# A change to a kernel

A Trainium2 kernel in raw Bass. Each change is traced through the code before it is run; then its result is given, and at the end why.

## The inputs

From the reference program:

~~~python
D_MODEL = 1024
BATCH = 1
SEQ = 512
DEPTH = 2
MLA_HEADS = 6
MLA_Q_RANK = 384
MLA_KV_RANK = 256
MLA_NOPE = 64
MLA_ROPE = 32
MLA_QK = MLA_NOPE + MLA_ROPE
MLA_V = 64
DIFF_HEADS = 4
DIFF_QK = 64
DIFF_V = 2 * DIFF_QK
GQA_HEADS = 6
GQA_KV_HEADS = 2
GQA_GROUP = GQA_HEADS // GQA_KV_HEADS
GQA_DIM = 64
GRID_W = 64
Q_BLOCK = 128
ROPE_THETA = 10000.0
EPS = 1e-6
FFN_HIDDEN = -(-(8 * D_MODEL) // (3 * 256)) * 256
IN_SIZES = [
    MLA_Q_RANK, MLA_KV_RANK, MLA_ROPE,
    DIFF_HEADS * 2 * DIFF_QK, DIFF_HEADS * 2 * DIFF_QK, DIFF_HEADS * DIFF_V,
    GQA_HEADS * GQA_DIM, GQA_KV_HEADS * GQA_DIM, GQA_KV_HEADS * GQA_DIM,
]
IN_WIDTH = sum(IN_SIZES)
IN_OFFSETS = [int(v) for v in np.cumsum(IN_SIZES)[:-1]]
MIX_WIDTH = MLA_HEADS * MLA_V + DIFF_HEADS * DIFF_V + GQA_HEADS * GQA_DIM
DEPTH_2 = 1
CTX_LEN = 256
CHUNK = 64
GLA_HEADS = 4
GLA_DK = D_MODEL // 2
GLA_DV = D_MODEL
GLA_DK_HEAD = GLA_DK // GLA_HEADS
GLA_DV_HEAD = GLA_DV // GLA_HEADS
GLA_RANK = 16
def setup_inputs(seed=0):
    out = dict(first_inputs(seed))
    for name, value in second_inputs(seed + 1).items():
        if name != "x":
            out[name + "_2"] = value
    return out
def setup_inputs(seed=0):
    import zlib
    import numpy as np
    out = dict(_drawn_inputs(seed))
    spreads = {}
    factors = {'mla_q_norm': 8.0,
     'mla_kv_norm': 5.486,
     'mla_q_gain': 8.0,
     'mla_k_gain': 8.0,
     'gqa_q_gain': 8.0,
     'gqa_k_gain': 8.0,
     'mlstm_conv_w_2': 7.554,
     'mlstm_conv_b_2': 8.0,
     'mlstm_norm_g_2': 3.428}
    for name, (base, spread) in spreads.items():
        noise = np.random.default_rng([zlib.crc32(name.encode()), seed]).standard_normal(out[name].shape)
        drawn = base * np.exp(spread * noise) if base else spread * noise
        out[name] = jnp.asarray(drawn.astype(out[name].dtype))
    for name, factor in factors.items():
        out[name] = (out[name] * factor).astype(out[name].dtype)
    return out
~~~

## The kernel

This version passes the check below. Parts that the changes do not touch are left out, as marked.

~~~python
import numpy as np
from itertools import chain
from contextlib import ExitStack
import concourse.bass as bass
from concourse import mybir
F32 = mybir.dt.float32
ALU = mybir.AluOpType
ACT = mybir.ActivationFunctionType
AX = mybir.AxisListType
D, S, L, P = 1024, 512, 2, 128
KT, TT = D // P, S // P
EPS = 1e-6
AH, AR, AC, AN, AQK, AV = 6, 384, 256, 64, 96, 64
# ... lines 14 to 21 left out
NH2, DK, DV = 4, 128, 256
# ... lines 23 to 31 left out
class Program:
    def __init__(self, engine, chain=None):
        self.e, self.chain, self.seen = engine, chain, {}
    def more(self, sem, k=1):
        self.seen[sem] = self.seen.get(sem, 0) + k
        self.e.wait_ge(sem, self.seen[sem])
    def do(self, ins, sem=None):
        sem = sem or self.chain
        ins.then_inc(sem, 1)
        self.more(sem)
    def also(self, sem):
        self.e.sem_inc(sem, 1)
    def release(self, sem):
        self.also(sem)
# ... lines 46 to 54 left out
    def take(self, engine):
        self.n += 1
        engine.wait_ge(self.filled, self.n)
        return self.banks[(self.n - 1) % len(self.banks)]
def build(nc, A, out):
    ctx = ExitStack()
    with ctx:
        def sb(name, shape, dt=F32):
            return ctx.enter_context(nc.sbuf_tensor(name, shape, dt))
        def sem(name):
            return ctx.enter_context(nc.semaphore(name))
# ... lines 66 to 142 left out
        T = R[:, 0:4608].rearrange("p (t c) -> p t c", t=TT)
# ... lines 144 to 158 left out
        TA = U[:, :, :].rearrange("p a c -> p (a c)")[:, 0:TT * 1152].rearrange("p (t c) -> p t c", t=TT)
# ... lines 160 to 197 left out
        def items_needed(p_):
            return max(ITEMS.index(item) for q_k in pair_items(p_) for item in q_k) + 1
# ... lines 200 to 205 left out
        def head(h):
            o = 8192 + (h % 2) * HB
            return (R[:, o:o + 512], R[:, o + 512:o + 1280],
                    R[:, o + 1280:o + 2822].rearrange("p (a c) -> p a c", a=6),
                    R[:, o + 2822:o + 3846].rearrange("p (a c) -> p a c", a=2))
# ... lines 211 to 243 left out
        raw = R[:, m_at:m_at + 1286]
# ... lines 245 to 288 left out
        PT = [PTb, SQ[:, :, 0:512]]
        ADA = [(m, 0) for m in range(16)] + [(m, 1) for m in range(16)] + [(m, 0) for m in range(16, 48)]
        ADA_FIRST, N_ADA = 5, len(ADA) // L
        const_in = sem("const_in")
        fg_in = [sem(f"fg_in{l}") for l in range(L)]
        x_in = [sem("x_in0"), sem("x_in1")]
        w_in = [sem(f"w_in{i}") for i in range(NSLOT)]
        read_by = []
        a_full, a_free = sem("a_full"), sem("a_free")
        d_full, d_free = sem("d_full"), sem("d_free")
        act_step, dve_step, pool_step = sem("act_step"), sem("dve_step"), sem("pool_step")
        setup = sem("setup")
# ... lines 301 to 306 stand in the diff
        sums_full, spread_full, inv_copied = sem("sums_full"), sem("spread_full"), sem("inv_copied")
        token_inv_ready, lat_eps_ready = sem("token_inv_ready"), sem("lat_eps_ready")
        gate_full, gate_scaled = sem("gate_full"), sem("gate_scaled")
        wo_in = sem("wo_in")
        root_ready = sem("root_ready")
        xn_ready = sem("xn_ready")
        x_ready = sem("x_ready")
        c_ready = sem("c_ready")
        csq_ready = sem("csq_ready")
        hsq_ready, hsq_used = sem("hsq_ready"), sem("hsq_used")
        ss_ready, rt_ready = sem("ss_ready"), sem("rt_ready")
        inv_ready = sem("inv_ready")
# ... lines 319 to 346 left out
        og_ready, og_root, og_normed, y_ready = sem("og_ready"), sem("og_root"), sem("og_normed"), sem("y_ready")
        head_in = sem("head_in")
        gr_ready, gr_abs, gr_min, gr_ln, rows_ready, rows_exp = [sem(n) for n in ("gr_ready", "gr_abs", "gr_min", "gr_ln", "rows_ready", "rows_exp")]
        emc_ready, u_permuted = sem("emc_ready"), sem("u_permuted")
        raw_ready, conv_ready, mqk_ready = sem("raw_ready"), sem("conv_ready"), sem("mqk_ready")
# ... lines 352 to 365 left out
        before = []
# ... lines 367 to 390 left out
        def layer_pieces(l):
            w = A["w_in"][l]
            for _, a, n in W_IN:
# ... lines 394 to 407 left out
        SECOND = ([(name, h) for h in range(NH2) for name in ("qk", "v", "gate")]
                  + [("v", NH2), ("gate", NH2), ("qk", NH2)]
                  + [(name, h) for h in range(NH2 + 1, 2 * NH2) for name in ("qk", "v", "gate")])
        N_PROJ = len(SECOND)
        SECOND += [("branch", m) for m in range(KT)] + [("out", j) for j in range(4)]
        PLACE = [j % 2 for j in range(N_PROJ)] + [(0, 2, 3)[j % 3] for j in range(KT + 4)]
        def place_parts(i, raw_at=None, n=256):
            if i < 2:
                return slot(i, KT, n), *piece_parts(i, n)
            at_ = LATE_AT + (i - 2) * SLOT
            a, b = [slice(o, o + KT * n) for o in (at_, at_ + SLOT // 2)]
            return [t.rearrange("p (k c) -> p k c", k=KT) for t in (R[:, a], R_parts[:, b], R_parts[:, a])]
# ... lines 420 to 422 left out
        def second_dmas(j):
            (name, h), w = SECOND[j], A["w_in_2"][0]
            dst = place_parts(PLACE[j])[0]
            if name == "branch":
                return [(dst[:, :, n * P:(n + 1) * P], cols(w, O_BR + n * D + h * P, O_BR + n * D + (h + 1) * P)) for n in range(2)]
            if name == "out":
                return [(dst, cols(A["w_out_2"][0], h * 256, (h + 1) * 256))]
            o, h = (O_GLA, O_ML)[h // NH2], h % NH2
            if name == "qk":
                return [(dst[:, :, n * DK:(n + 1) * DK], cols(w, o[n] + h * DK, o[n] + (h + 1) * DK)) for n in range(2)]
            n = 2 if name == "v" else 3
            return [(dst, cols(w, o[n] + h * DV, o[n] + (h + 1) * DV))]
        read_second, branch_read = [None] * len(SECOND), []
        def branch_raw(m, n):
            return slot(1, KT, P, m % 2 * (SLOT // 2) + n * KT * P)
        PROJECTIONS = [("q", 0), ("k", 1), ("k", 0)] + [("v", t) for t in range(6)] + [("gate", 0), ("gate", 1)]
# ... lines 439 to 443 left out
        def norm_rope_A(pg, e, l, t, tmp):
            for j in range(2):
                Tq = TA[:, t, j * 576:(j + 1) * 576].rearrange("p (h d) -> p h d", h=AH)
                pg.do(e.tensor_tensor(Tq, Tq, bc(rsA[:, t, j * 6:(j + 1) * 6], AQK, 2), ALU.mult))
                pg.do(e.tensor_tensor(Tq, Tq, bc(gA[:, l, j, :], AH, 1), ALU.mult))
# ... lines 449 to 453 left out
                pg.do(e.tensor_tensor(ta, r, bc(ropeA[:, t, 0, :], AH, 1), ALU.mult))
                pg.do(e.tensor_tensor(tb, sw, sin, ALU.mult))
                pg.do(e.tensor_tensor(r, ta, tb.rearrange("p h s d -> p h (s d)"), ALU.add),
                      aT_ready if j == 1 else None)
        def rotate(*args):
            for _ in rotation(*args):
# ... lines 460 to 487 left out
        gla_squares, mlstm_squares = R[:, g_at + 3584:g_at + 3840], kdm[:, 0:DV]
        POOL_TILES = 4
        def permute(pg, e, k, scratch):
            for part in (x_high(k), u_low(k)):
                pg.do(e.tensor_copy(scratch.rearrange("p (c r) -> p c r", r=8), part.bitcast(F32).rearrange("p (r c) -> p c r", c=64)))
                pg.do(e.tensor_copy(part, scratch))
        def finish_act(act, ap, ab, f):
            ysb = R[:, 14208:14208 + TT * D].rearrange("p (t c) -> p t c", t=TT)
            for t in range(TT):
                for half in range(2):
                    bank = ab.take(act)
                    ap.do(f(ysb[:, t, half * 512:(half + 1) * 512], bank[:, :], ACT.Copy), a_free)
# ... lines 500 to 502 left out
        def _(pool):
            pg = Program(pool, pool_step)
# ... lines 505 to 549 left out
            def low_part(l, j):
                n_ = W_IN[j][2]
                i = piece_landed(l, j)[0]
                high, low = piece_parts(i, n_)
                pg.more(piece_high)
                pg.do(nc.gpsimd.tensor_tensor(low, slot(i, KT, n_), high.bitcast(F32), ALU.subtract), piece_low)
            def weigh(l, p_):
                a = l * N_PAIR + p_
                r = 2 * (a % 8)
                pg.more(sums_inverted)
                pg.do(nc.gpsimd.tensor_tensor(PX[a % 4], PX[a % 4], bc(rinv[:, r:r + 2], S, 2), ALU.mult), weighted)
            def output_norm(l, t):
                o = O[:, t, :].rearrange("p (h d) -> p h d", h=BH)
                pg.do(nc.gpsimd.tensor_tensor(o, o, bc(ssO[:, t, :], BV, 2), ALU.mult))
                pg.do(nc.gpsimd.tensor_tensor(o, o, bc(gO[:, l, :], BH, 1), ALU.mult), o_ready)
            def fold_squares():
                pg.more(sq_ready)
                for k in range(1, KT - 1):
                    pg.more(sq_ready)
                    pg.do(nc.gpsimd.tensor_tensor(xn[:, 0, :], xn[:, 0, :], xn[:, k, :], ALU.add), folded)
                pg.seen[sq_ready] += 1
            def first_low(l):
                g = l * NF
                pool.wait_ge(wh_ready, g + 1)
                pg.do(nc.gpsimd.tensor_tensor(wL[:, g % 2, :], raws[:, g % 2, :], wH[:, g % 2, :].bitcast(F32), ALU.subtract),
                      first_wl_ready)
            def conditioning(l):
                pool.wait_ge(cs_ready, 1)
                for a in range(l * N_ADA, (l + 1) * N_ADA):
# ... lines 579 to 581 left out
                    pg.do(nc.gpsimd.tensor_tensor(w_, w_, bc(cvec[:, :, ADA[a][1]], P, 2), ALU.mult))
                    for n_ in (4, 2, 1):
                        pg.do(nc.gpsimd.tensor_tensor(w[:, 0:n_ * P], w[:, 0:n_ * P], w[:, n_ * P:2 * n_ * P], ALU.add),
# ... lines 585 to 588 left out
            pg.seen[piece_high] = 1
            between = [tables, lambda: head_gains(0), lambda: head_gains(1), vectors, lambda: feature_gains(1)]
            for l in range(L):
                for j in range(len(W_IN)):
# ... lines 593 to 596 left out
                    if j == 8:
                        pg.more(gqa_inv_ready)
                    if j >= 9:
                        rotate(pg, nc.gpsimd, j - 9, Tg, rsG, gtmp, 8, GD, gG, ropeG, gT_ready, l, 6, True)
                rotate(pg, nc.gpsimd, 3, Tg, rsG, gtmp, 8, GD, gG, ropeG, gT_ready, l, 6, True)
# ... lines 602 to 604 left out
                pg.more(inv_ready)
                for t in range(TT):
                    norm_rope_A(pg, nc.gpsimd, l, t, ptmp)
                for p_ in range(N_DIFF, N_PAIR):
                    weigh(l, p_)
                    if p_ in OUTPUT_NORM_AT:
                        if p_ == OUTPUT_NORM_AT[0]:
                            pg.more(diff_inv_ready)
                        output_norm(l, OUTPUT_NORM_AT.index(p_))
                conditioning(l)
            pg.more(x_ready, KT * 2 * L)
            pool.dma_start(tribias, A["c_tribias"]).then_inc(tab_in, 16)
            pool.dma_start(tri, A["c_tri"]).then_inc(tab_in, 16)
            pool.dma_start(pick, A["c_pick"]).then_inc(tab_in, 16)
# ... lines 619 to 631 stand in the diff
                raw_, high, low = small_parts(at_, n_)
                pg.do(nc.gpsimd.tensor_copy(high, raw_))
                pg.do(nc.gpsimd.tensor_tensor(low, raw_, high.bitcast(F32), ALU.subtract), done)
            pool.wait_ge(wl_ready, L * NF)
            split_piece(0)
            split_small(lr_in, LR_AT, 2 * RANK, lr_split)
            for j in range(1, 4):
                split_piece(j)
            split_small(gates_in, GATES_AT, 16, gates_split)
            for j in range(4, SECOND.index(("gate", NH2))):
                split_piece(j)
            pool.wait_ge(head_in, NH2)
            for k in range(POOL_TILES):
                permute(pg, nc.gpsimd, k, ptile)
            pg.also(u_permuted)
            for j in range(SECOND.index(("gate", NH2)), len(SECOND)):
                split_piece(j)
            pg.seen[sq_ready] = 2 * L * KT
            pg.seen[folded] = 2 * L * (KT - 2)
# ... lines 651 to 654 left out
        def _(pe):
            pp = Program(pe)
            ab, db = Banks(A_BANKS, a_full, a_free), Banks(DB_RING, d_full, d_free)
# ... lines 658 to 672 left out
            def run(steps):
                for _ in steps:
# ... lines 675 to 724 left out
            def part_transposes(l, item, released):
                nonlocal item_at
                n = ITEMS.index(item)
# ... lines 728 to 730 left out
                for t in range(TT):
                    if item[0] == "m":
                        at_ = h * AQK + (AH * AQK if item[1] == "k" else 0)
                        v_ = TA[:, t, at_:at_ + AQK]
                    elif item[0] == "d":
                        v_ = T[:, t, (512 if item[1] == "k" else 0) + h * P:][:, 0:P]
                    else:
                        v_ = Tg[:, t, h * P:(h + 1) * P]
                    ins = nc.tensor.transpose(bank[0:item_rows(item), t * P:(t + 1) * P], v_, ident[:, :])
# ... lines 740 to 742 left out
            def attend(l):
# ... lines 744 to 747 left out
                def beside(p_):
                    for item in BESIDE.get(p_, ()):
                        n = ITEMS.index(item)
# ... lines 751 to 824 left out
                released[id(A_BANKS[0])] = released[id(A_BANKS[1])] = (a_free, ab.n)
                for p_ in range(N_PAIR + 4):
# ... lines 827 to 833 left out
                    if p_ in DIFF_OUTPUTS_AT:
                        diff_outputs(DIFF_OUTPUTS_AT.index(p_))
# ... lines 836 to 839 left out
            def layer(l):
# ... lines 841 to 843 left out
                for what, a, n in W_IN:
                    i = weights()
                    pp.more(piece_low)
                    high, low = piece_parts(i, n)
# ... lines 848 to 857 left out
                    def by_token(c, width):
                        for t in range(TT):
                            three(ab.fill(pe)[:, 0:width],
                                  lambda k: x_tokens(k, t),
                                  lambda k: [p_[:, k, c:c + width] for p_ in (high, low)])
                            if l > 0 and a == c1 and t == 0:
                                stream_sums(l)
                    if what == "latent":
                        for m in range(n // P):
                            three(halves(ab.fill(pe)[:, :]), lambda k: [p_[:, k, m * P:(m + 1) * P] for p_ in (high, low)],
                                  lambda k: [halves(x_high(k)), x_low(k) if k < KT // 2 else halves(x_low(k))])
                        if n % P:
                            m = n // P * P
                            three(halves(ab.fill(pe)[0:RD, :]), lambda k: [p_[:, k, m:m + RD] for p_ in (high, low)],
# ... lines 872 to 876 left out
                    if what == "latent" and n % P:
                        square_sum(0, 3, lambda k: QK[:, k, :], csq_ready, PTb[:, 0, :])
                        square_sum(3, 5, lambda k: QK[:, k, :], csq_ready, PTb[:, 1, :])
                        pe.wait_ge(a_free, rope_taken)
# ... lines 881 to 921 left out
            def ffn(l):
                before.append(len(read_by))
                if l < L:
                    pe.wait_ge(a_free, ab.n)
# ... lines 926 to 943 left out
                for q in range(NF):
# ... lines 945 to 947 left out
                    elif q == 0:
# ... lines 949 to 984 left out
                elif l == L:
# ... lines 986 to 990 left out
            pe.wait_ge(a_free, ab.n)
# ... lines 992 to 1011 left out
            def small(at_, n):
                _, high, low = small_parts(at_, n)
                return lambda k: (high[:, k, :], low[:, k, :])
            def piece_columns(j, a, n):
                _, high, low = place_parts(PLACE[j])
                return lambda k: (high[:, k, a:a + n], low[:, k, a:a + n])
# ... lines 1018 to 1028 left out
            def projections(h):
                def steps(name, m=0):
                    j = SECOND.index(("qk" if name in "qk" else name, h))
                    pe.wait_ge(piece_split, j + 1)
                    bank = ab.fill(pe)
                    if name == "v":
                        f_, t = (XcP, m) if m < CT else (XP, m - CT)
                        o, a, b = bank[:, 0:DV], lambda k: [x[:, t * P:(t + 1) * P] for x in f_(k)], piece_columns(j, 0, DV)
# ... lines 1037 to 1060 left out
            def gla_scan(h, d, nxt):
                _, _, v_, _ = head(h)
# ... lines 1063 to 1070 left out
                pe.wait_ge(a_free, transposed)
# ... lines 1072 to 1105 left out
            pe.wait_ge(a_free, ab.n)
# ... lines 1107 to 1128 left out
            pe.wait_ge(a_free, gates_out)
# ... lines 1130 to 1145 left out
            def mlstm_scan(h, d, nxt):
                q_, k_, v_, _ = head(h)
# ... lines 1148 to 1172 left out
                pe.wait_ge(a_free, transposed)
# ... lines 1174 to 1182 left out
            def branch_gates(m, n):
                j = N_PROJ + m
# ... lines 1185 to 1187 left out
            for h in range(NH2):
# ... lines 1189 to 1198 left out
                if h + 1 < NH2:
                    run(nxt("gate", 1))
# ... lines 1201 to 1203 left out
            pp.more(y_ready, 2 * NH2)
# ... lines 1205 to 1213 left out
            for m in range(KT):
                j = N_PROJ + KT + m // 2
# ... lines 1216 to 1229 left out
        def _(sp):
# ... lines 1231 to 1241 left out
            def load_ffn(l):
# ... lines 1243 to 1245 left out
                else:
                    sp.wait_ge(*read_second[max(j for j in range(len(SECOND)) if PLACE[j] == 0)])
                for q in range(NF):
# ... lines 1249 to 1251 left out
                    elif q >= 2:
# ... lines 1253 to 1281 left out
            def load_second(j):
                i = PLACE[j]
                if last[i] is not None:
                    sp.wait_ge(*read_second[last[i]])
                elif i >= 2:
                    sp.wait_ge(y_ready, 2 * NH2)
                last[i] = j
                for dst, src in second_dmas(j):
                    sp.dma_start(dst, src).then_inc(piece_in[i], 16)
            def load_branch(m):
                sp.wait_ge(*(branch_read[m - 2] if m >= 2 else read_second[N_PROJ - 1]))
# ... lines 1293 to 1301 left out
            for j in range(1, N_PROJ + 1):
# ... lines 1303 to 1307 left out
            load_second(N_PROJ + 1)
            load_second(N_PROJ + 2)
            for m in range(2, KT):
                load_branch(m)
                if m + 1 < KT:
                    load_second(N_PROJ + m + 1)
            for j in range(N_PROJ + KT, len(SECOND)):
# ... lines 1315 to 1318 left out
        def _(act):
            ap = Program(act, act_step)
            ab = Banks(A_BANKS, a_full, a_free)
# ... lines 1322 to 1327 left out
            def split_next(l):
                j = next(pieces[l], None)
                if j is not None:
                    (i, landed), n = piece_landed(l, j), W_IN[j][2]
                    act.wait_ge(w_in[i], landed)
                    ap.do(f(piece_parts(i, n)[0], slot(i, KT, n), ACT.Copy), piece_high)
            def high_tile(dst, k):
                ap.more(scaled)
                ap.do(f(dst, Pb[:, k % 2, :], ACT.Copy), high_ready)
# ... lines 1337 to 1346 left out
            def stream_root():
                ap.more(sums_full)
                ap.do(f(rt[:, :], NB[:, 0:TT], ACT.Sqrt, bias=eps[:, :], scale=1.0 / D), root_ready)
            root_table()
            for k in range(KT):
                bank = ab.take(act)
                ap.do(f(xT[:, k, :], bank[:, :], ACT.Copy), a_free)
                ap.also(x_ready)
# ... lines 1355 to 1361 left out
            ap.do(f(rt[:, :], ssg[:, :], ACT.Sqrt, bias=eps[:, :], scale=1.0 / D), root_ready)
            ap.seen[x_ready] = KT
            def root(nt=TT):
                bank = ab.take(act)
                ap.do(f(rt[:, 0:nt], bank[:, 0:nt], ACT.Sqrt, bias=eps[:, :], scale=1.0 / D), a_free)
                ap.also(root_ready)
# ... lines 1368 to 1374 left out
            def copy_out(dst, src, sem=None):
                ap.do(f(dst, src, ACT.Copy), sem)
            def scaled_out(dst, src, t, sem=None):
                ap.do(f(dst, src, ACT.Copy, scale=rt[:, t:t + 1]), sem)
            def high(l, item):
                n = ITEMS.index(item)
                act.wait_ge(qk_full, l * len(ITEMS) + n + 1)
                r = item_rows(item)
                ap.do(f(QKP[0:r, ITEM_SLOTS[item][0], :], ITEM_BANK[n][0:r, :], ACT.Copy), qk_high)
            def attend(l):
# ... lines 1385 to 1394 left out
                def transposed(p_):
                    act.wait_ge(pt_full, pt0 + banks_filled(p_) + 1)
                    ap.do(f(PT[(first + p_) % 2][:, 0, :], A_BANKS[0][:, :], ACT.Copy), pt_act)
                def diff_output(p_):
                    h, t, r = p_ // TT, p_ % TT, 2 * ((first + p_) % 8)
                    act.wait_ge(v_full, l * N_DIFF + p_ + 1)
                    ap.do(f(O[:, t, h * BV:(h + 1) * BV], D_BANKS[0][:, 0:BV], ACT.Copy, scale=rinv[:, r:r + 1]), v_done)
# ... lines 1402 to 1405 left out
                for p_ in range(N_PAIR + 5):
# ... lines 1407 to 1412 left out
                    if p_ >= 1:
                        for item in BESIDE.get(p_ - 1, ()):
                            high(l, item)
# ... lines 1416 to 1419 left out
                    if p_ == OUTPUT_ROOT_AT:
                        ap.do(f(ssO[:, :, :], ssO[:, :, :], ACT.Sqrt, bias=eps[:, :], scale=1.0 / BV), rt_ready)
                    if p_ - 1 in DIFF_OUTPUTS_AT:
                        i = DIFF_OUTPUTS_AT.index(p_ - 1)
                        act.wait_ge(mix_full, l * BH + i + 1)
                        ap.do(f(mixT[3 + i], D_BANKS[1][:, :], ACT.Copy), mix_done)
            def layer(l):
# ... lines 1427 to 1433 left out
                for j in range(4):
                    for t in range(TT):
                        bank = ab.take(act)
                        scaled_out(T[:, t, j * 256:(j + 1) * 256], bank[:, 0:256], t, a_free)
# ... lines 1438 to 1441 left out
                ap.do(f(rs[:, :, :], ss[:, :, :], ACT.Sqrt, bias=eps[:, :], scale=1.0 / BD), rt_ready)
                for c in range(GK):
                    for t in range(TT):
                        bank = ab.take(act)
                        scaled_out(Tg4[:, t, :, c, :], bank[:, 0:192].rearrange("p (i c) -> p i c", c=GD), t, a_free)
# ... lines 1447 to 1449 left out
                for t in range(TT):
                    bank = ab.take(act)
                    scaled_out(Tg[:, t, 384:512], bank[:, 0:128], t)
                    scaled_out(V[:, t, VG:VG + 128], bank[:, 128:256], t, a_free)
# ... lines 1454 to 1457 left out
                ap.do(f(rsG[:, :, :], ssG[:, :, :], ACT.Sqrt, bias=eps[:, :], scale=1.0 / GD), rt_ready)
                for j in range(5):
                    bank = ab.take(act)
                    copy_out(cT[:, j, :], bank[:, :], a_free)
# ... lines 1462 to 1465 left out
                copy_out(ropeT, bank[0:RD, :], a_free)
                for j, n in ((0, AR), (1, AC)):
                    bank = ab.take(act)
                    ap.do(f(PTb[:, j, :], bank[:, :], ACT.Sqrt, bias=eps[:, :], scale=1.0 / n), a_free)
                    ap.also(root_ready)
                bank = ab.take(act)
                for t in range(TT):
                    scaled_out(krt[:, t, :], bank[:, t * RD:(t + 1) * RD], t, a_free if t == TT - 1 else None)
                for c in (0, 256):
                    for t in range(TT):
                        bank = ab.take(act)
                        scaled_out(V[:, t, VB + c:VB + c + 256], bank[:, 0:256], t, a_free)
                        if t == 1:
                            split_next(l)
                    if c == 0:
                        for item in BESIDE[-2]:
                            high(l, item)
                for item in BESIDE[-1]:
                    high(l, item)
                if l == 0:
                    act.wait_ge(c_in, 32)
                    ap.do(f(cvec[:, :, :], cvec[:, :, :], ACT.Silu), cs_ready)
# ... lines 1488 to 1490 left out
                for half in range(2):
                    for t in range(TT):
                        bank = ab.take(act)
                        copy_out(TA[:, t, half * 288:(half + 1) * 288], bank[:, 0:288], a_free)
                        head_squares(TA[:, t, half * 288:(half + 1) * 288], 288)
                    next(attention)
                for half in range(2):
                    for t in range(TT):
# ... lines 1499 to 1501 left out
                        copy_out(tk[:, :, 0:AN], b[:, :, 0:AN])
                        copy_out(V[:, t, half * 192:(half + 1) * 192].rearrange("p (h c) -> p h c", h=3), b[:, :, AN:], a_free)
                        copy_out(tk[:, :, AN:], bc(krt[:, t, :], 3, 1))
                        head_squares(TA[:, t, 576 + half * 288:576 + (half + 1) * 288], 288)
                ap.more(ss_ready)
                ap.do(f(rsA[:, :, :], ss[:, :, 0:12], ACT.Sqrt, bias=eps[:, :], scale=1.0 / AQK), rt_ready)
                for _ in attention:
# ... lines 1509 to 1518 left out
            def split_high(l, q):
# ... lines 1520 to 1524 left out
                ap.do(f(wH[:, g % 2, 0:n], raws[:, g % 2, 0:n], ACT.Copy), wh_ready)
# ... lines 1526 to 1534 left out
            def ffn_silu(l):
                for q in range(NF):
                    if q < FT:
                        n = l * FT + q + 1
                        if l < L:
                            act.wait_ge(gate_scaled, n)
                            ap.do(f(Pb[:, q % 2, :], Pb[:, q % 2, :], ACT.Silu), silu_ready)
                        else:
                            bank = ab.take(act)
                            act.wait_ge(silu_used, n - 2)
                            ap.do(f(Pb[:, q % 2, :], bank[:, :], ACT.Silu), a_free)
                            ap.also(silu_ready)
# ... lines 1547 to 1561 left out
                    if ada_at(l, q) is not None:
                        m, c = ADA[ada_at(l, q)]
                        ap.more(ada_full)
                        ap.do(f(mod[:, m, c:c + 1], SP[1][:, 1, 0:1], ACT.Copy), ada_read)
# ... lines 1566 to 1573 left out
            ap.do(f(rsg[:, 0:CT], ssg[:, 0:CT], ACT.Sqrt, bias=eps[:, :], scale=1.0 / D), ctx_root)
            ap.more(ctx_inverse)
            for t in range(CT):
                ap.do(f(ctxin[:, t, :], ctxin[:, t, :], ACT.Copy, scale=rsg[:, t:t + 1]), ctx_ready)
            for k in range(KT):
                high_tile(x_high(k), k)
                if k % 2 == 0:
                    bank = ab.take(act)
                half = bank[:, k % 2 * 256:(k % 2 + 1) * 256]
                gain, shift = gm[:, 1, k:k + 1], mod[:, k, 1:2]
                ap.do(f(ctxT[:, k, :], half, ACT.Identity, bias=shift, scale=gain))
                ap.do(f(ctx_high_part(k), half, ACT.Identity, bias=shift, scale=gain), a_free if k % 2 else None)
                if k % 2:
                    ap.also(ctx_split)
# ... lines 1588 to 1616 stand in the diff
                for a, n in ((0, 256), (256, 512)):
                    bank = ab.take(act)
                    ap.do(f(W1[:, a:a + n], bank[:, 0:n], ACT.Identity, bias=bdec[:, d, h:h + 1]), a_free)
                ap.do(f(W2, W1, ACT.Abs), z_ready)
                ap.do(f(W2, W2, ACT.Exp, scale=-1.0))
                ap.do(f(W2, W2, ACT.Ln, bias=ones[:, 0:1]), ln_ready)
                ap.more(b_ready)
                ap.do(f(W4, W3[:, 256:768], ACT.Exp, scale=1.0 / 16), eq_ready)
                ap.do(f(W5, W3[:, 256:768], ACT.Exp, scale=-1.0 / 16), ek_ready)
                last = W3.rearrange("p (c l) -> p c l", l=CH)[:, :, CH - 1 if d == 0 else 0]
                ap.do(f(dec[:, d, :], last, ACT.Exp, scale=1.0 / 16), dec_ready)
                evacuate(h + 1, *beside)
                ap.more(b2_ready)
                ap.do(f(W2, W1, ACT.Exp, scale=1.0 / 16), ekd_ready)
            def keys_by_token(dst):
                for a, n in ((0, 4), (4, 2)):
                    bank = ab.take(act)
                    copy_out(dst[:, a:a + n, :], bank[:, 0:n * P].rearrange("p (a c) -> p a c", a=n), a_free)
            def head_norm(scratch):
# ... lines 1636 to 1638 left out
                ap.do(f(rsg[:, :], ssg[:, :], ACT.Sqrt, bias=eps[:, :], scale=1.0 / DV), og_root)
# ... lines 1640 to 1643 left out
            for h in range(NH2):
# ... lines 1645 to 1653 left out
                evacuate(n_, ("v", 5), ("gate", 0))
                head_norm(gla_squares)
                evacuate(n_, ("gate", 1))
            act.wait_ge(y_ready, NH2)
            bank = ab.take(act)
            copy_out(G16[:, 0:256], bank[0:16, 0:256], a_free)
            bank = ab.take(act)
            copy_out(G16[:, 256:768], bank[0:16, :], a_free)
            evacuate(NH2, ("q", 0))
            for g in range(4):
                for a, n in ((0, 256), (256, 512)):
                    bank = ab.take(act)
                    ap.do(f(GR[:, g, a:a + n], bank[0:NH2, 0:n], ACT.Identity, bias=bgate[:, g:g + 1]), a_free)
            ap.do(f(LT, GR[:, 1:4:2, :], ACT.Abs), gr_abs)
            ap.do(f(LT, LT, ACT.Exp, scale=-1.0))
            ap.do(f(LT, LT, ACT.Ln, bias=ones[0:NH2, 0:1]), gr_ln)
            def activate(h):
                q_, k_, _, _ = head(h)
                ap.more(conv_ready)
                ap.do(f(q_, q_, ACT.Silu))
                ap.do(f(k_, k_, ACT.Silu), mqk_ready)
            evacuate(NH2, ("k", 0), ("k", 1))
            for d in range(2):
# ... lines 1677 to 1680 left out
                ap.do(f(rM[d], rM[d], ACT.Exp, scale=-1.0), rows_exp)
# ... lines 1682 to 1685 left out
            for h in range(NH2):
# ... lines 1687 to 1692 left out
                for d in range(2):
                    if d == 0:
                        bank = ab.take(act)
                        ap.do(f(KQ, bank[:, :].rearrange("p (a c) -> p a c", a=TT), ACT.Copy, scale=float(DK) ** -0.5), a_free)
                        ap.also(kq_ready)
                    beside(("v", (1, 4)[d]))
                    ap.more(wexp_in)
                    ap.do(f(Wm, Wm, ACT.Exp), wexp_ready)
                    keys_by_token(kdtm)
                    beside(*((("v", 2), ("v", 3)), (("v", 5), ("gate", 0)))[d])
                head_norm(mlstm_squares)
                beside(("gate", 1))
                if h + 1 < NH2:
                    activate(h + 1)
            for n in range(2 * KT):
                bank = ab.take(act)
                if n >= 2:
# ... lines 1710 to 1715 stand in the diff
            finish_act(act, ap, ab, f)
        @block.vector
        def _(dve):
            vp = Program(dve, dve_step)
            db = Banks(DB_RING, d_full, d_free)
            v = nc.vector
            vp.do(v.memset(ones[:, :], 1.0), setup)
            vp.do(v.memset(eps[:, :], EPS), setup)
            vp.do(v.memset(ss[:, :, :], 1.0))
            vp.do(v.memset(mod[:, 16:48, 1:2], 0.0))
            def set_gains():
                dve.wait_ge(const_in, 16 * N_CONST)
                for l in range(L):
                    for g, d_ in ((gA, AQK), (gB, BD), (gG, GD)):
                        vp.do(v.tensor_scalar(g[:, l, 0, :], g[:, l, 0, :], float(d_) ** -0.5, None, ALU.mult))
# ... lines 1731 to 1765 left out
            def low(l, item):
                n = ITEMS.index(item)
# ... lines 1768 to 1770 left out
            def attend(l):
# ... lines 1772 to 1796 left out
                for p_ in range(N_PAIR + 5):
# ... lines 1798 to 1805 left out
                    if p_ >= 1:
                        for item in BESIDE.get(p_ - 1, ()):
                            low(l, item)
# ... lines 1809 to 1811 left out
            def layer(l):
                if l == 0:
                    dve.wait_ge(fg_in[0], 64)
                    for k in range(KT):
# ... lines 1816 to 1819 left out
                        if k == 6:
                            n_ = W_IN[0][2]
                            high, low_ = piece_parts(0, n_)
                            vp.more(piece_high)
                            vp.do(v.tensor_tensor(low_, slot(0, KT, n_), high.bitcast(F32), ALU.subtract), piece_low)
# ... lines 1825 to 1835 left out
                vp.also(ss_ready)
# ... lines 1837 to 1850 left out
                vp.also(ss_ready)
                vp.more(rt_ready)
                vp.do(v.reciprocal(rsG[:, :, :], rsG[:, :, :]), gqa_inv_ready)
                for _ in turning:
# ... lines 1855 to 1861 left out
                for item in BESIDE[-2] + BESIDE[-1]:
                    low(l, item)
# ... lines 1864 to 1870 left out
                vp.also(ss_ready)
                vp.more(rt_ready)
                vp.do(v.reciprocal(rsA[:, :, :], rsA[:, :, :]), inv_ready)
                for _ in attention:
                    pass
                for m in range(KT):
                    bank = db.take(dve)
                    vp.do(v.tensor_tensor(xT[:, m, :], xT[:, m, :], bank[:, :], ALU.add), d_free)
                    vp.also(x_ready)
# ... lines 1880 to 1903 left out
            def low_part_of(high, low, k):
                vp.more(high_ready)
                vp.do(v.tensor_tensor(low, Pb[:, k % 2, :], high.bitcast(F32), ALU.subtract), xn_ready)
# ... lines 1907 to 1914 left out
            def scaled_products(l):
                for j in range(FT):
# ... lines 1917 to 1923 left out
                    vp.also(silu_used)
# ... lines 1925 to 1927 left out
            def norm_into_parts(gain, shift, x_l, x_h, beside=None):
                inv = spread(beside=beside)
                def low(k):
                    vp.more(high_ready)
                    vp.do(v.tensor_tensor(x_l(k), Pb[:, k % 2, :], x_h(k).bitcast(F32), ALU.subtract), xn_ready)
                for k in range(KT):
# ... lines 1934 to 1938 left out
                    if k >= 1:
                        low(k - 1)
                low(KT - 1)
# ... lines 1942 to 1946 left out
            def split(high, low, value, sem):
                vp.do(v.tensor_copy(high, value))
                vp.do(v.tensor_tensor(low, value, high.bitcast(F32), ALU.subtract), sem)
# ... lines 1950 to 1954 left out
            def ffn_products(l):
                for j in range(FT):
# ... lines 1957 to 1960 left out
                    vp.also(silu_used)
                    split_low(l, j + 2)
                    split(hH[:, j, :], hL[:, j, :], t, h_ready)
            def ffn_sums(l, add):
                for m in range(KT):
# ... lines 1966 to 1969 left out
                    vp.also(x_ready)
# ... lines 1971 to 1998 left out
            def decays(h, d):
                q_, k_, _, _ = head(h)
                if d == 0:
                    vp.more(head_in)
# ... lines 2003 to 2012 left out
                vp.do(v.tensor_tensor(qd[:, d, :], q_, W4, ALU.mult))
                vp.more(ek_ready)
                vp.do(v.tensor_tensor(ki[:, d, :], k_[:, 256:768], W5, ALU.mult))
                vp.more(ekd_ready)
                vp.do(v.tensor_tensor(kd[:, d, :], k_, W2, ALU.mult), qk_decayed)
            def states(order, st, width, scale):
                for s_, c in enumerate(order[:-1]):
# ... lines 2020 to 2022 left out
                    else:
                        vp.do(v.scalar_tensor_tensor(st[:, s_ + 1, 0:width], st[:, s_, 0:width], scale(c), bank[:, 0:width],
                                                     ALU.mult, ALU.add), d_free)
                vp.also(st_ready)
            def gla_outputs(h, d):
                bank = db.take(dve)
                vp.do(v.copy_predicated(SC[:, d], bc(tri[:, d, :], TT, 1), bank[:, :].rearrange("p (a c) -> p a c", a=TT)), d_free)
                vp.also(sc_ready)
                states(gla_order(d), ST, DV, lambda c: dec[:, d, c:c + 1])
                for t in range(TT):
                    bank = db.take(dve)
                    if d == 0:
                        vp.do(v.tensor_copy(og[:, t, :], bank[:, 0:DV]), d_free)
                    else:
                        vp.do(v.tensor_tensor(og[:, t, :], og[:, t, :], bank[:, 0:DV], ALU.add), d_free)
            def head_outputs(h, j, dst):
                g_ = head(h)[3]
                vp.also(og_ready)
# ... lines 2041 to 2044 left out
                vp.also(og_normed)
                for m in range(2):
                    bank = db.take(dve)
                    o, x, g = dst[:, 2 * h + m, :], bank[:, :], g_[:, m, :]
# ... lines 2049 to 2052 left out
                vp.also(y_ready)
            for h in range(NH2):
                decays(h, 0)
                if h == NH2 - 1:
                    for k in range(POOL_TILES, KT):
                        permute(vp, v, k, og_row)
                    vp.also(u_permuted)
# ... lines 2060 to 2099 left out
            def convolve(h):
                q_, k_, v_, _ = head(h)
                vp.more(raw_ready)
                for dst, at_, n, c in ((q_, 0, 512, h), (k_[:, 0:256], 514, 256, NH2 + h), (k_[:, 256:768], 772, 512, NH2 + h)):
                    vp.do(v.tensor_scalar(dst, raw[:, at_ + 1:at_ + 1 + n], convw[:, 1, c:c + 1], convb[:, c:c + 1], ALU.mult, ALU.add))
                    vp.do(v.scalar_tensor_tensor(dst, raw[:, at_:at_ + n], convw[:, 0, c:c + 1], dst, ALU.mult, ALU.add))
                    last = v.scalar_tensor_tensor(dst, raw[:, at_ + 2:at_ + 2 + n], convw[:, 2, c:c + 1], dst, ALU.mult, ALU.add)
                    vp.do(last, conv_ready if at_ == 772 else None)
            rows(0)
            for a in (0, 513, 514, 771, 772, 1285):
                vp.do(v.memset(raw[:, a:a + 1], 0.0))
            vp.do(v.memset(head(0)[2][:, :, DV:DV + 1], 1.0))
# ... lines 2112 to 2115 left out
            vp.do(v.memset(head(1)[2][:, :, DV:DV + 1], 1.0), emc_ready)
            def mlstm_outputs(h, d):
                q_, k_, _, _ = head(h)
                scale = float(DK) ** -0.5
# ... lines 2120 to 2216 left out
~~~

## The check

Each version is built for the chip and then run in the instruction-level simulator with its race detector on. The run must end, and the outputs must be finite and agree with the reference within bounds. A version can fail by a data race, a semaphore race, a deadlock, NaN or inf, wrong values, a read of memory that it has not written, or a refusal by the build. The simulator fills memory that was never written with NaN and refuses most reads of bytes that still belong to an earlier tile.

## Change 1, to the kernel above

~~~diff
--- before.py
+++ after.py
@@ -301,6 +301,7 @@
         piece_in = [sem(f"piece_in{i}") for i in range(4)]
         br_in = [sem("br_in0"), sem("br_in1")]
         lr_in, gates_in = sem("lr_in"), sem("gates_in")
+        second_high = sem("second_high")
         piece_split, lr_split, gates_split = sem("piece_split"), sem("lr_split"), sem("gates_split")
         ctx_root, ctx_inverse, ctx_split = sem("ctx_root"), sem("ctx_inverse"), sem("ctx_split")
         sq_ready, folded = sem("sq_ready"), sem("folded")
@@ -619,13 +620,13 @@
             pg.do(nc.gpsimd.memset(wup, 0.0))
             for d in range(2):
                 pool.dma_start(wup[d * RANK:(d + 1) * RANK, d, :], A["gla_w_up_2"][0, d]).then_inc(tab_in, 16)
-            landed = [0] * 4
             def split_piece(j):
-                i = PLACE[j]
-                landed[i] += 16 * len(second_dmas(j))
-                pool.wait_ge(piece_in[i], landed[i])
-                raw_, high, low = place_parts(i)
-                pg.do(nc.gpsimd.tensor_copy(high, raw_))
+                raw_, high, low = place_parts(PLACE[j])
+                if j == 0:
+                    pool.wait_ge(piece_in[0], 16 * len(second_dmas(0)))
+                    pg.do(nc.gpsimd.tensor_copy(high, raw_))
+                else:
+                    pool.wait_ge(second_high, j)
                 pg.do(nc.gpsimd.tensor_tensor(low, raw_, high.bitcast(F32), ALU.subtract), piece_split)
             def split_small(came, at_, n_, done):
                 pool.wait_ge(came, 16)
@@ -1588,29 +1589,45 @@
             def rank_rows(a, n):
                 bank = ab.take(act)
                 copy_out(lrT[:, a:a + n], bank[0:32, 0:n], a_free)
+            landed = [16 * len(second_dmas(0)), 0, 0, 0]
+            def second_part(j):
+                i = PLACE[j]
+                landed[i] += 16 * len(second_dmas(j))
+                act.wait_ge(piece_in[i], landed[i])
+                raw_, high, _ = place_parts(i)
+                ap.do(f(high, raw_, ACT.Copy), second_high)
+            units = [0] * N_PROJ
             def evacuate(h, *jobs):
                 q_, k_, v_, g_ = head(h)
                 mlstm = h >= NH2
                 for name, m in jobs:
-                    if h >= 2:
-                        act.wait_ge(y_ready, h - 1)
-                    bank = ab.take(act)
-                    if name == "v":
-                        copy_out(v_[:, m, 0:DV], bank[:, 0:DV], a_free)
-                    elif name == "gate":
-                        ap.do(f(g_[:, m, :], bank[:, :], ACT.Sigmoid if mlstm else ACT.Silu), a_free)
-                        if m == 1 and not mlstm:
-                            ap.also(head_in)
-                    elif mlstm:
-                        a_, n = (1, 512) if name == "q" else ((515, 256), (773, 512))[m]
-                        copy_out(raw[:, a_:a_ + n], bank[:, 0:n], a_free)
-                        if name == "k" and m == 1:
-                            ap.also(raw_ready)
-                    elif name == "q":
-                        ap.do(f(q_, bank[:, :], ACT.Copy, scale=float(DK) ** -0.5), a_free)
-                    else:
-                        a_, n = ((0, 256), (256, 512))[m]
-                        copy_out(k_[:, a_:a_ + n], bank[:, 0:n], a_free)
+                    evacuate_one(h, name, m)
+                    j = SECOND.index(("qk" if name in "qk" else name, h))
+                    units[j] += 1
+                    if units[j] == (1 if name == "gate" else 2):
+                        second_part(j + 1)
+            def evacuate_one(h, name, m):
+                q_, k_, v_, g_ = head(h)
+                mlstm = h >= NH2
+                if h >= 2:
+                    act.wait_ge(y_ready, h - 1)
+                bank = ab.take(act)
+                if name == "v":
+                    copy_out(v_[:, m, 0:DV], bank[:, 0:DV], a_free)
+                elif name == "gate":
+                    ap.do(f(g_[:, m, :], bank[:, :], ACT.Sigmoid if mlstm else ACT.Silu), a_free)
+                    if m == 1 and not mlstm:
+                        ap.also(head_in)
+                elif mlstm:
+                    a_, n = (1, 512) if name == "q" else ((515, 256), (773, 512))[m]
+                    copy_out(raw[:, a_:a_ + n], bank[:, 0:n], a_free)
+                    if name == "k" and m == 1:
+                        ap.also(raw_ready)
+                elif name == "q":
+                    ap.do(f(q_, bank[:, :], ACT.Copy, scale=float(DK) ** -0.5), a_free)
+                else:
+                    a_, n = ((0, 256), (256, 512))[m]
+                    copy_out(k_[:, a_:a_ + n], bank[:, 0:n], a_free)
             def decay_exponents(h, d, beside=()):
                 if 2 * h + d:
                     act.wait_ge(qk_decayed, 2 * h + d)
@@ -1710,6 +1727,10 @@
                     act.wait_ge(gate_used, n - 1)
                 ap.do(f(Pb[:, n % 2, :], bank[:, :], ACT.Sigmoid), a_free)
                 ap.also(gate_ready)
+                if n % 2 or n == 2 * KT - 2:
+                    second_part(N_PROJ + (n + 1) // 2 + (n == 2 * KT - 1))
+            for j in range(N_PROJ + KT + 2, len(SECOND)):
+                second_part(j)
             second_ffn_inputs()
             ffn_silu(L)
             root()
~~~

### Trace

1. The hunks.
 - Hunk 1 adds the semaphore `second_high`.
 - Hunk 2 removes the Pool `landed` list. For `j == 0` Pool still waits `piece_in[0]` and writes `high`. For `j >= 1` it waits `second_high >= j`, then writes only `low` and increments `piece_split`.
 - Hunk 3 adds, on the scalar engine, `landed = [16 * len(second_dmas(0)), 0, 0, 0]`, `second_part(j)` and `units`. It moves the evacuation body to `evacuate_one` and calls `second_part(j + 1)` at a chosen unit of piece j.
 - Hunk 4 adds `second_part` calls in the loop `for n in range(2 * KT)`, and a tail loop over `range(N_PROJ + KT + 2, len(SECOND))`.

2. The tables.
 - The first comprehension of `SECOND` gives j = 0..11 (qk, v, gate for heads 0..3). Then `("v", 4)` is 12, `("gate", 4)` is 13 and `("qk", 4)` is 14. Heads 5..7 give 15..23, so `N_PROJ = 24`.
 - Branch pieces are 24..31 and out pieces are 32..35, so `len(SECOND) = 36`.
 - `PLACE` alternates 0, 1 for j < 24. For 24..35 it is 0,2,3,0,2,3,0,2,3,0,2,3.
 - `second_dmas` returns 2 transfers for qk and branch, and 1 for v, gate and out. Each transfer adds 16 to `piece_in[i]`.

3. Is the new scalar write legal? `ap.do(f(high, raw_, ACT.Copy), second_high)` has the form of `split_next`, which writes `piece_parts(i, n)[0]` from a slot with Copy. Source and destination are both in SBUF, and `high` comes from `R_parts` or `piece_parts`, the views that Pool wrote before. `f` is already in use in that block. `.do` puts the increment on the activation itself, so Pool sees a completed write.

4. Can `high` be overwritten while TensorE still reads the previous piece of that place? For j = 3 (place 1), the load runs `sp.wait_ge(*read_second[last[i]])` with last = 1, so it is issued only after the read of piece 1 is signalled. `second_part(3)` then waits `piece_in[1]` at its full count. The Trainium skill's DMA page says that only the full increment means the data has landed, and the cumulative count is complete here because the next load of a place waits on the earlier piece's readers. Those readers also waited on `piece_split`, so Pool's low part of piece 1 has finished reading the raw data. The assignments to `read_second` are left out, but Pool's former write of `high` depended on them in the same way.

5. Are the projection calls of `second_part` in order, once each? The thresholds are 1 for a gate, which has 2 units, and 2 for qk and v, which have 3 and 6. Each threshold is crossed by equality once. Piece 0 gives `second_part(1)` after q and one k, piece 1 gives 2 after two v units, and piece 2 gives 3 after gate 0. In the middle, `("v", 4)` = 12 gives 13, `("gate", 4)` = 13 gives 14 and `("qk", 4)` = 14 gives 15, agreeing with `evacuate(NH2, ("q", 0))` coming after the y wait. The last is `("gate", 7)` = 23, which gives 24. `units` has 24 entries, so index 23 is inside. Some evacuate calls are left out, but the printed ones keep this order.

6. Could a wait there be circular? At piece j, `second_part(j + 1)` needs the load of j+1, which needs the reads of j-1. A scalar evacuation of piece j takes a bank that TensorE filled after issuing j-1's matmuls, and matmuls complete in program order. Piece 24 (place 0) needs piece 22, `("v", 7)`, which comes before gate 7. Pool reaches `permute` after piece 12, waiting `head_in` for four heads; `evacuate_one` still gives `ap.also(head_in)` at gate 1 of each GLA head, and `second_part(12)` after gate (3,0) needs only piece 10 read. No cycle shows. Lines 1303 to 1307 of the loader are left out and nothing is claimed of them.

7. The values of `landed` on entering hunk 4: place 0 includes piece 24, while places 2 and 3 are at 0. These match the loads, since `load_second(25)` is the first at place 2 and `load_second(26)` the first at place 3.

8. The loop of hunk 4, with `KT = 8` and n = 0..15. The condition is `n % 2 or n == 14`, and the argument is `24 + (n + 1) // 2 + (n == 15)`.
 - n = 1: 25. n = 3: 26. n = 5: 27. n = 7: 28. n = 9: 29. n = 11: 30.
 - n = 13: 24 + 14 // 2 = 31.
 - n = 14: 24 + 15 // 2 + 0 = 24 + 7 = 31.
 - n = 15: 24 + 8 + 1 = 33.
 - Tail: `range(34, 36)` gives 34 and 35.

 Piece 31 is taken twice and piece 32 never.

9. What does the second call for 31 wait on? `PLACE[31]` is `(0, 2, 3)[7 % 3]` = 2. Place 2 serves pieces 25, 28, 31 and 34.
 - After n = 1, `landed[2] = 32`.
 - After n = 7, it is 64.
 - After n = 13, it is 96, and the wait is met by three branch loads.
 - At n = 14, `landed[i] += 16 * len(second_dmas(j))` adds 32 again, giving 128.

 The printed loader sends 32 + 32 + 32 for 25, 28 and 31, and `second_dmas(34)` is an out piece with one transfer, 16. The greatest possible total on `piece_in[2]` is 112. `load_branch` fills slot 1, and `br_in` is the semaphore pair named for it. Thus `act.wait_ge(piece_in[2], 128)` has nothing left that can meet it.

10. Is n = 14 reached? `second_part(25)` waits on a load behind `y_ready >= 8`, which VectorE signals after the heads whose scalar work is already issued. `second_part(27)` at n = 5 needs piece 24's reads and the load issued at m = 2 behind `branch_read[0]`; both belong to m = 0, banks n = 0 and 1. Piece 31 is loaded at m = 6 behind `branch_read[4]` and piece 28's reads, all earlier than n = 13. Pool gets `second_high = 31` from the first call, makes the low part and raises `piece_split`, so TensorE can fill bank n = 14. The scalar engine evacuates it, signals `gate_ready`, then stops at the wait for 128.

11. What follows the stop? Bank n = 15 is never evacuated, so its `gate_ready` never comes, and the second FFN's scalar work and `finish_act` are never reached. Had the duplicate got through, `second_high` would count 32 without the high part of piece 32 having been made, giving wrong data for an out piece. That lies behind the stop.

12. Weighing. The projection handover orders its reads and writes by the landed count, `second_high` and the loader's reader waits, so no race is seen before the end. The index arithmetic at n = 14 repeats piece 31 and demands 128 from a semaphore that tops out at 112, on every schedule. The forecast is a run that stops with the scalar engine waiting on `piece_in[2]`, before any wrong value can reach an output.

Verdict before the run: it deadlocks (chance of passing: 3 in 100).

### Result

The version deadlocked.

~~~text
DeadlockException: Deadlock detected!
simulate(): machine quiescent with 8 timeline(s) still parked — deadlock:
  Core 0: ACT is stuck at I-20512 (Activation, kernel.py:1598): piece_in2 (Sem118) is 112 and must be >= 128. Everything found on this core that adds to it has run; SP I-16541 (DMACopy, kernel.py:1291) is the last in program order.
  Core 0: PL is stuck at I-1434 (TensorTensor, kernel.py:630): second_high (Sem124) is 31 and must be >= 32. ACT I-20512 (Activation, kernel.py:1598) would add 1, but ACT is stuck at it; 3 more instructions would add to it.
  Core 0: PE is stuck at I-14037 (EventSemaphore, just before kernel.py:669): br_ready (Sem238) is 7 and must be >= 8. DVE I-25322 (TensorTensor, kernel.py:1970) would add 1, but comes 4 instructions after I-25315, where DVE is stuck.
  Core 0: DVE is stuck at I-25315 (TensorTensor, kernel.py:2178): gate_ready (Sem236) is 15 and must be >= 16. ACT I-20518 (EventSemaphore, just before kernel.py:1598) would add 1, but comes 3 instructions after I-20512, where ACT is stuck.
  Core 0: SP is stuck at I-16543 (DMACopy, kernel.py:1291): d_full (Sem110) is 342 and must be >= 344. PE I-14061 (Matmult, kernel.py:669) would add 1, but comes 24 instructions after I-14037, where PE is stuck; 39 more instructions would add to it.
~~~

## Trying a fix

Steps 8 to 10 found this fault. ACT's line has `piece_in2` at 112, must be >= 128: the second request for piece 31, at n = 14. Pool's `second_high` 31 of 32 is the absent piece 32. The call must name 32 at n = 14 and keep 33 at n = 15.

~~~diff
--- before.py
+++ after.py
@@ -1729,5 +1729,5 @@
                 ap.also(gate_ready)
                 if n % 2 or n == 2 * KT - 2:
-                    second_part(N_PROJ + (n + 1) // 2 + (n == 2 * KT - 1))
+                    second_part(N_PROJ + (n + 1) // 2 + (n >= 2 * KT - 2))
             for j in range(N_PROJ + KT + 2, len(SECOND)):
                 second_part(j)
~~~

The arguments become 25 to 31, then 32 and 33, with 34 and 35 in the tail, so `landed[2]` ends at 112. Piece 32 needs only the readers of piece 29, already issued. The new risk is piece 35: the scalar engine waits there until piece 32's output matmuls are done, and left-out vector code could in turn need the scalar engine. The message shows those matmuls signalled through `d_full`, so a cycle is unlikely. Chance of passing: 90 in 100.

The patched version passed the check.

The run confirms that the whole program ends with correct outputs in the simulator; the patched version was not run on a chip. The patch cures the fault and gives up nothing of the change. "Piece 32 needs only the readers of piece 29" is too narrow: its load also follows `load_branch(7)`, which waits on `branch_read[5]`. That the wait on `d_full` is for piece 32's readers is read from `PLACE` and `load_second`: the load after piece 34's is piece 35's, and it waits on `read_second[32]`, whose value is set in left-out lines.

## Why change 1 failed

A wait for at least a count can pass only if the increments that have run and those that can still run together reach that count. The rule comes from `wait_ge` and the message. Before the change, Pool's consecutive ranges over `SECOND` called `split_piece` once for each piece, so every landed total matched the loads. A chip would hang too, since no instruction supplies the missing increments; the Trainium skill's page on debugging hangs lists an unsatisfiable semaphore wait as a cause.

The trace in hindsight. Steps 8 and 9 decided it, and both hold. Step 11's view that bank n = 15 is never evacuated agrees with `gate_ready` at 15. Its remark on wrong data behind the stop was not run; it is the same index error, and the patched version does not have it. Step 4 leaned on left-out assignments to `read_second`, step 5 on left-out `evacuate` calls and step 6 on the left-out loader lines. The patched version, which keeps the projection handover, settles those doubts for the simulator.

To carry over. When a change moves numbered work into another loop through an index formula with a special last trip, list every index it yields, the last two trips above all, check each occurs once, and sum the increments each wait can receive.
